# A change to a kernel

A Trainium2 kernel in raw Bass. Each change is traced through the code before it is run; then its result is given, and at the end why.

## The inputs

From the reference program:

~~~python
D_MODEL = 2048
BATCH = 1
SEQ = 256
DEPTH = 1
GRID_W = 64
N_META = 16
EPS = 1e-6
NEG_INF = -1e30
NA_HEADS = 8
NA_HEAD_DIM = 128
NA_WIN_ROWS = 8
NA_WIN_COLS = 16
NA_COL_BLOCK = 16
NA_KEY_COLS = NA_COL_BLOCK + NA_WIN_COLS
MLA_HEADS = 8
MLA_Q_RANK = 512
MLA_KV_RANK = 256
MLA_NOPE_DIM = 128
MLA_ROPE_DIM = 64
MLA_V_DIM = 128
MLA_QK_DIM = MLA_NOPE_DIM + MLA_ROPE_DIM
ROPE_THETA = 10000.0
Q_BLOCK = 128
D_FF = 5632
CONV_W = 3
NA_WIDTH = NA_HEADS * NA_HEAD_DIM
MLA_WIDTH = MLA_HEADS * MLA_V_DIM
D_MIX = NA_WIDTH + MLA_WIDTH
IN_COLS = 3 * NA_WIDTH + MLA_Q_RANK + MLA_KV_RANK + MLA_ROPE_DIM
IN_SPLITS = [NA_WIDTH, 2 * NA_WIDTH, 3 * NA_WIDTH, 3 * NA_WIDTH + MLA_Q_RANK, 3 * NA_WIDTH + MLA_Q_RANK + MLA_KV_RANK]
HEAD_DIM = 128
MOBA_HEADS = 8
MOBA_BLOCK = 256
MOBA_TOPK = 3
MOBA_Q_CHUNK = 32
SB_HEADS = 8
SB_Q_BLOCK = 128
POOL_WINDOWS = (2, 4, 8, 16)
POOL_GROUPS = len(POOL_WINDOWS)
POOL_GROUP = 256
POOL_WIDTH = POOL_GROUP * POOL_GROUPS
N_BRANCH = 3
def setup_inputs(seed=0):
    out = dict(first_inputs(seed))
    for name, value in second_inputs(seed + 1).items():
        if name != "x":
            out[name + "_2"] = value
    return out
def setup_inputs(seed=0):
    import zlib
    import numpy as np
    out = dict(_drawn_inputs(seed))
    spreads = {}
    factors = {'conv_b': 8.0,
     'norm_mix_2': 6.208,
     'norm_ffn_2': 17.829,
     'pool_scale_2': 8.0,
     'norm_final_2': 7.919,
     'rel_bias_2': 4.884}
    for name, (base, spread) in spreads.items():
        noise = np.random.default_rng([zlib.crc32(name.encode()), seed]).standard_normal(out[name].shape)
        drawn = base * np.exp(spread * noise) if base else spread * noise
        out[name] = __import__('jax').numpy.asarray(drawn.astype(out[name].dtype))
    for name, factor in factors.items():
        out[name] = (out[name] * factor).astype(out[name].dtype)
    return out
~~~

## The kernel

This version passes the check below. Parts that the changes do not touch are left out, as marked.

~~~python
from contextlib import ExitStack
import numpy as np
import concourse.bass as bass
from concourse import mybir
F32 = mybir.dt.float32
F32R = mybir.dt.float32r
ACT = mybir.ActivationFunctionType
ALU = mybir.AluOpType
AX_X = mybir.AxisListType.X
P = 128
D = 2048
DB = D // P
META = 16
SEQ = 256
L = META + SEQ
Q0 = META - 2
NQ = L - Q0
QT = 3
QR = NQ // QT
# ... lines 20 to 22 left out
HEADS = 8
EPS = 1e-6
NEG = -1e30
FF = 5632
FFB = FF // P
GRID = 64
ROWS = SEQ // GRID
RPR, RPW = 15, 2 * GRID - 1
ROPE = 64
# ... lines 32 to 34 left out
DISTS = 2 * SEQ - 1
COPIES = 32
BUCKETS = 32
# ... lines 38 to 45 left out
VEC_SIZES = dict(mix_g=DB, ffn_g=DB, conv_w=3 * FFB, conv_b=FFB, cq_g=CQB, ckv_g=CKVB, na_q_g=1,
                 na_k_g=1, q_nope_g=1, q_rope_g=1, k_nope_g=1, k_rope_g=1, out_g=DB, mix2_g=DB,
                 ffn2_g=DB, final_g=DB, pool_scale=HEADS)
VEC = {name: sum(list(VEC_SIZES.values())[:i]) for i, name in enumerate(VEC_SIZES)}
# ... lines 50 to 59 left out
def chunks_behind(at, j=0):
    return at.n + j if isinstance(at, At) else at.i * at.chunks + (at.first.n + j)
def groups_behind(at, per, j=0):
# ... lines 63 to 65 left out
        return at.past(chunks, groups)
    return Turn(at.first.past(chunks, groups), at.i, at.chunks, at.groups)
def slot_of(at, j):
    return (at.n + j if isinstance(at, At) else at.first.n + j) % RING
def loads_of_slot(at, j):
# ... lines 71 to 77 stand in the diff
    with ExitStack() as ctx:
        def sb(name, shape, dt=F32):
            return ctx.enter_context(nc.sbuf_tensor(name, shape, dt))
        def sem(name):
            return ctx.enter_context(nc.semaphore(name))
# ... lines 83 to 95 left out
        small = sb("small", [P, 4, 3])
# ... lines 97 to 103 left out
        def at(name, offset, shape, dt=F32):
            return nc.alloc_sbuf_tensor_at(name, shape, dt, offset=arena + offset)
# ... lines 106 to 123 left out
        vt = at("vt", T0 + 7616, [P, 3, P])
        sx = at("sx", T0 + 9152, [P, 3, L])
        pt = at("pt", T0 + 12416, [P, 3, NQ])
        sqr = at("sqr", T0 + 12416, [ROPE, L])
        qg = at("qg", T0 + 13504, [ROPE, L])
        osq = at("osq", T0 + 14592, [P, NQ])
        oq = at("oq", T0, [P, 4, NQ])
        mq = at("mq", T0, [P, 3, SEQ])
# ... lines 132 to 135 left out
        osq_na = at("osq_na", 38080, [P, NQ])
        spare = quads[:].rearrange("p a e n -> p (a e n)")
        sx_na = spare[:, 0:3 * L].rearrange("p (t n) -> p t n", t=3)
        pt_na = spare[:, 3 * L:3 * (L + NQ)].rearrange("p (t n) -> p t n", t=3)
        vt_na = spare[:, 3 * (L + NQ):3 * (L + NQ + P)].rearrange("p (t n) -> p t n", t=3)
        small_na = spare[:, 3 * (L + NQ + P):3 * (L + NQ + P) + 12].rearrange("p (k t) -> p k t", k=4)
        ss_na = rs_a
        dist = quad_a[0:HEADS].rearrange("p e n -> p (e n)")[:, 0:DISTS + 1]
        onehot_s = at("onehot_s", T0 + 2048, [BUCKETS, DISTS + 1])
# ... lines 145 to 151 stand in the diff
        qkvu = at("qkvu", 0, [P, 56, SEQ])
        yah = at("yah", 57344, [P, HEADS, SEQ], F32R)
        yal = at("yal", 65536, [P, HEADS, SEQ], F32R)
        ph = at("ph", 0, [P, HEADS, SEQ], F32R)
        pl = at("pl", 8192, [P, HEADS, SEQ], F32R)
# ... lines 157 to 166 left out
        invc = sb("invc", [P, 4, META])
# ... lines 168 to 174 left out
        acc = ctx.enter_context(nc.psum_tensor("acc", [P, 4, 512], F32))
        aux = ctx.enter_context(nc.psum_tensor("aux", [P, 4, 512], F32))
        cos_s, sin_s, kpe, kpe_sq = (tab[:, k, :] for k in range(4))
        kpe_g = quad_b[0:ROPE, 3, :]
        raw_landed = [sem(f"raw_landed{s}") for s in range(RING)]
        hi_ready, lo_ready = sem("hi_ready"), sem("lo_ready")
        chunk_used = sem("chunk_used")
        block_done = sem("block_done")
        bank_free = sem("bank_free")
        vec_landed, consts_landed, eps_ready = sem("vec_landed"), sem("consts_landed"), sem("eps_ready")
        h_landed = [sem(f"h_landed{q}") for q in range(4)]
        warm_ready = sem("warm_ready")
        xh_ready = sem("xh_ready")
        sq_ready, sq_used = sem("sq_ready"), sem("sq_used")
        x_ready = sem("x_ready")
        ss_ready, ss_sum, rs_ready = sem("ss_ready"), sem("ss_sum"), sem("rs_ready")
# ... lines 191 to 200 stand in the diff
        hg_ready, out_ready, stored = sem("hg_ready"), sem("out_ready"), sem("stored")
        STEPS = ("sqn", "sq", "sqa", "vc", "sums", "rs", "qk", "vtp", "vt", "scores", "sx", "exp", "p", "pt", "ptc", "ptd", "pv", "out", "done")
        S = {k: {s: sem(f"{k}_{s}") for s in STEPS} for k in ("na", "mla", "moba")}
        SB = {s: sem(f"sb_{s}") for s in ("copy", "z", "v", "zs", "ln", "sp", "cum", "u", "exp", "a", "pv", "out", "done")}
        class Att:
            def __init__(self, kind, rows, tiles, keys, key_rows, scale, sx, pt, vt, osq, small, ss):
                self.sx, self.pt, self.vt, self.osq, self.small, self.ss = sx, pt, vt, osq, small, ss
                self.kind, self.rows, self.tiles, self.keys, self.scale = kind, rows, tiles, keys, scale
# ... lines 209 to 214 stand in the diff
        AT_CQ = At()
        AT_CKV = AT_CQ.past(CD, 1)
        AT_QUP = AT_CKV.past(CD, 1)
        AT_KVUP = AT_QUP.past(6, 3)
        AT_QKV = AT_KVUP.past(4, 4)
# ... lines 220 to 234 left out
        NCONST = 3 * 16
        NA_DMAS = 7
# ... lines 237 to 241 left out
        def _(sp):
# ... lines 243 to 245 left out
            sp.dma_start(vec[:], vecs).then_inc(vec_landed, 16)
            def load_h(q):
                sp.dma_start(h[:, 4 * q:4 * q + 4, :], hT[:, 4 * q:4 * q + 4, :]).then_inc(h_landed[q], 16)
# ... lines 249 to 258 left out
            for dst, src in ((ones_s[:], ones), (ident_s[:], ident), (tab[:, 0:2, :], cos_sin)):
                sp.dma_start(dst, src).then_inc(consts_landed, 16)
# ... lines 261 to 264 left out
            for q in range(4):
                sp.wait_ge(out_ready, q + 1)
                sp.dma_start(out[:, 4 * q:4 * q + 4, :], h[:, 4 * q:4 * q + 4, META:L]).then_inc(stored, 16)
            sp.wait_ge(stored, 64)
        @block.gpsimd
        def _(pool):
            pool.dma_start(onehot_s[:], onehot).then_inc(dist_landed, 16)
            pool.dma_start(neg_s[:], neg).then_inc(dist_landed, 16)
            pool.dma_start(relT_s[:], relT).then_inc(dist_landed, 16)
            pool.dma_start(triu_s[:], triu).then_inc(tables_landed, 16)
            pool.dma_start(invc[:], inv_count).then_inc(tables_landed, 16)
            pool.wait_ge(dist_ready, 1)
# ... lines 277 to 285 stand in the diff
                    .then_inc(bias_landed, 16)
                for r in range(ROWS):
                    a = 0
                    while a < GRID:
                        q = r * GRID + a + 2
                        n = min(GRID - a, QR - q % QR)
                        src = bass.AP(rp.tensor, i * (RPR * GRID) + (a * HEADS * RPR + 7 - r) * GRID,
                                      [[HEADS * RPR * GRID, n], [GRID, ROWS], [1, GRID]])
# ... lines 294 to 301 stand in the diff
                pool.wait_ge(bias_free, i + (HEADS + 1))
                for t in range(2):
                    for p in range(0, P, COPIES):
                        pool.dma_start(bias2[p:p + COPIES, t, :],
                                       bass.AP(dist_dram.tensor, i * (DISTS + 1) + (SEQ - 1 - t * P - p),
                                               [[HEADS * (DISTS + 1) - 1, COPIES], [1, SEQ]])).then_inc(bias_landed, 16)
            pool.wait_ge(MOBA.s["done"], HEADS + 1)
            pool.dma_start(tril_s[:], tril).then_inc(tables_landed, 16)
            pool.wait_ge(bank_free, 4 + 4 * AT_MERGEA.g)
            pool.wait_ge(tables_landed, 48)
# ... lines 312 to 316 left out
            for g, w in enumerate(WINDOWS):
                u = qkvu[:, 6 * HEADS + 2 * g:6 * HEADS + 2 * g + 2, :]
                src, step = u, 1
                while step < w:
                    dst = pool_b[:] if step in (2, 8) else pool_a[:]
                    then(pool.tensor_copy(dst[:, :, 0:step], src[:, :, 0:step]))
                    then(pool.tensor_tensor(dst[:, :, step:SEQ], src[:, :, step:SEQ], src[:, :, 0:SEQ - step], ALU.add))
                    src, step = dst, 2 * step
                then(pool.tensor_tensor(src[:, :, 0:META], src[:, :, 0:META],
                                        invc[:, g, :].unsqueeze(1).to_broadcast([P, 2, META]), ALU.mult))
                then(pool.tensor_scalar(src[:, :, META:SEQ], src[:, :, META:SEQ], 1.0 / w, None, ALU.mult))
                then(pool.tensor_tensor(src, src, u, ALU.subtract))
                then(pool.tensor_copy(ph[:, 2 * g:2 * g + 2, :], src))
# ... lines 330 to 333 left out
        def _(act):
            def high_part(at, j):
# ... lines 336 to 339 left out
                act.activation(whi[:, slot_of(at, j), :], raw[:, slot_of(at, j), :], ACT.Copy).then_inc(hi_ready, 1)
            def high_parts(at, count, first=0):
                for j in range(first, count):
                    high_part(at, j)
            def inv_rms(dst, src, n_features, wait, wait_n, done):
                act.wait_ge(wait, wait_n)
                act.activation(dst, src, ACT.Ln, scale=1.0 / n_features, bias=eps_s[:, 0:1])
                act.drain()
                act.activation(dst, dst, ACT.Exp, scale=-0.5).then_inc(done, 1)
            def residual(at, b0, gain, cols, dst_cols, chunks, first=0, ahead=False):
                high_parts(at, chunks, first)
                if ahead:
                    high_part(shifted(at, chunks, 1), 0)
                for ob in range(4):
                    act.wait_ge(bank_free, groups_behind(at, 4, 4 + ob + 1))
                    if gain is not None:
                        act.activation(xh[:, bass.ds(b0 + ob, 1), dst_cols], h[:, bass.ds(b0 + ob, 1), cols],
                                       ACT.Copy, scale=vec[:, bass.ds(b0 + (VEC[gain] + ob), 1)])\
                            .then_inc(xh_ready, 1)
                n = cols.stop - cols.start
                act.activation(quad_b[:, :, 0:n], h[:, bass.ds(b0, 4), cols], ACT.Square).then_inc(sq_ready, 1)
            def exponentials(a, hd):
# ... lines 362 to 375 stand in the diff
            def outputs(a, hd, dst, gain):
                act.wait_ge(a.s["pv"], hd + 1)
                act.activation(flat(dst[:, bass.ds(hd, 1), 0:NQ]), aux[:, 3, 0:NQ], ACT.Copy,
                               scale=vec[:, bass.ds(hd + gain, 1)])
                act.activation(a.osq[:], aux[:, 3, 0:NQ], ACT.Square).then_inc(a.s["out"], 1)
            def mla_squares(hd):
                act.activation(sq2[:, 0, :], flat(qnope[:, bass.ds(hd, 1), :]), ACT.Square)
                act.activation(sq2[:, 1, :], flat(knope[:, bass.ds(hd, 1), :]), ACT.Square).then_inc(MLA.s["sqn"], 1)
                act.activation(vc[:], flat(vmla[:, bass.ds(hd, 1), :]), ACT.Copy)
            def mla_rope_squares(hd):
                act.activation(sqr[:], flat(qrope[:, bass.ds(hd, 1), :]), ACT.Square)
                act.activation(qg[:], flat(qrope[:, bass.ds(hd, 1), :]), ACT.Copy,
                               scale=vec[0:ROPE, VEC["q_rope_g"]:VEC["q_rope_g"] + 1]).then_inc(MLA.s["sq"], 1)
# ... lines 389 to 392 left out
            def na_values(hd):
                act.wait_ge(bank_free, 4 + 4 * (AT_QKV.g + 3 * (hd // 4) + 3))
                act.activation(vc_na[:], qkv[:, 2 * HEADS + hd, :], ACT.Copy).then_inc(NA.s["vc"], 1)
# ... lines 396 to 398 left out
            for q in range(4):
                act.wait_ge(h_landed[q], 16)
                for b in range(4 * q, 4 * q + 4):
                    act.activation(xh[:, b, :], h[:, b, :], ACT.Copy, scale=vec[:, VEC["mix_g"] + b:VEC["mix_g"] + b + 1])\
# ... lines 403 to 413 left out
            def latent(at, k0, blocks, gain, c0):
                act.wait_ge(bank_free, groups_behind(at, 4, 4 + 4))
                for k in range(blocks):
                    act.activation(lath[:, k0 + k, c0:L], quad_a[:, k, c0:L], ACT.Copy,
                                   scale=vec[:, gain + k:gain + k + 1])
                return act.activation(quad_b[:, 0:blocks, c0:L], quad_a[:, 0:blocks, c0:L], ACT.Square)
            high_parts(AT_CKV, 2)
            latent(AT_CQ, 0, CQB, VEC["cq_g"], Q0).then_inc(lat_hi, 1)
            high_parts(AT_CKV, 4, 2)
# ... lines 423 to 432 stand in the diff
                high_parts(AT_KVUP.past(g, g), 1)
            act.wait_ge(dist_ready, 1)
            act.wait_ge(bank_free, 4 + 4 * AT_QKV.g)
            mla_squares(0)
# ... lines 437 to 504 left out
            def ffn(start, turn0, k, before_silu):
                def turn(at, i, first):
# ... lines 507 to 512 left out
                    act.activation(acth[:, bass.ds(i * 4, 4), :], quad_a[:, :, 0:SEQ], ACT.Copy).then_inc(act_hi, 1)
# ... lines 514 to 526 left out
            with act.Fori(0, HEADS) as i:
                at = Turn(AT_IN2S, i, CD, 1)
                act.activation(mq[:], qkvu[:, 0:3 * HEADS, :].rearrange("p (s e) n -> p s e n", e=HEADS)
                               [:, :, bass.ds(i, 1), :].rearrange("p s e n -> p s (e n)"), ACT.Copy)\
                    .then_inc(MOBA.s["qk"], 1)
                for j in range(CD):
                    high_part(at, j)
                    if j == 0:
                        act.wait_ge(MOBA.s["scores"], i + 1)
                        act.activation(flat(vt[:, 0:2, :]), aux[:, 3, 0:2 * P], ACT.Copy).then_inc(MOBA.s["vt"], 1)
# ... lines 537 to 540 left out
                    elif j == 5:
                        act.wait_ge(MOBA.s["pv"], i + 1)
                        act.activation(flat(yah[:, bass.ds(i, 1), :]), aux[:, 3, 0:SEQ], ACT.Copy).then_inc(MOBA.s["out"], 1)
# ... lines 544 to 546 left out
            act.wait_ge(MOBA.s["done"], HEADS + 1)
            with act.Fori(0, 4) as i:
                at = Turn(AT_MERGEA, i, CD + CH, 2)
                for j in range(CD + CH):
# ... lines 551 to 556 left out
                    if step == 0:
                        act.wait_ge(SB["z"], hd + 1)
                        act.activation(flat(sbv[:]), aux[:, 1, 0:2 * P], ACT.Copy).then_inc(SB["v"], 1)
                        act.wait_ge(SB["zs"], hd + 1)
                        act.activation(sbl[:], sbz[:], ACT.Abs)
                        act.drain()
                        act.activation(sbl[:], sbl[:], ACT.Exp, scale=-1.0)
                        act.drain()
                        act.activation(sbl[:], sbl[:], ACT.Ln, bias=1.0).then_inc(SB["ln"], 1)
                    elif step == 3:
                        act.wait_ge(SB["u"], hd + 1)
                        act.activation(sbl[:], sbz[:], ACT.Exp).then_inc(SB["exp"], 1)
                    elif step == 5:
                        act.wait_ge(SB["pv"], hd + 1)
                        act.activation(flat(ych[:, bass.ds(hd, 1), :]), aux[:, 3, 0:SEQ], ACT.Copy).then_inc(SB["out"], 1)
# ... lines 572 to 587 left out
            for i in range(4):
# ... lines 589 to 595 left out
                act.activation(mh[:, 4 * i:4 * i + 4, :], msum[:, 4 * i:4 * i + 4, :], ACT.Copy).then_inc(m_hi, 1)
# ... lines 597 to 601 left out
            def times_final_g(b):
                act.activation(h[:, b, META:L], h[:, b, META:L], ACT.Copy,
                               scale=vec[:, VEC["final_g"] + b:VEC["final_g"] + b + 1]).then_inc(hg_ready, 1)
            for k in range(3):
                residual(AT_DOWN2.past(k * CF, k), 4 * k, None, slice(META, L), None, CF)
                act.drain()
# ... lines 608 to 612 left out
            for ob in range(4):
                act.wait_ge(bank_free, groups_behind(at, 4, 4 + ob + 1))
                act.activation(quad_b[:, ob, 0:SEQ], h[:, DB - 4 + ob, META:L], ACT.Square).then_inc(sq_ready, 1)
# ... lines 616 to 619 left out
        def _(dve):
# ... lines 621 to 625 left out
            def low_parts(at, count, first=0):
                for j in range(first, count):
                    low_part(at, j)
# ... lines 629 to 633 left out
            def times_rms(at, chunks, dst, cols, scale=None, rows=P):
                scale = rstd if scale is None else scale
# ... lines 636 to 640 left out
            def add_squares(n):
                for ob in range(4):
                    if ob:
                        dve.drain()
                    last = dve.tensor_tensor(ss[:, L - n:L], ss[:, L - n:L], quad_b[:, ob, 0:n], ALU.add)
                return last
            def residual(at, b0, chunks, gain, cols, dst_cols, xh0, sq0, scale=None, first=0, ahead=False):
                low_parts(at, chunks, first)
                n = cols.stop - cols.start
                for ob in range(4):
                    wait_block(at, chunks, ob)
                    src = acc[:, ob, 0:n]
                    if scale is not None:
                        dve.tensor_tensor(quad_a[:, ob, 0:n], src, scale[:, 0:n], ALU.mult)
                        dve.drain()
                        src = quad_a[:, ob, 0:n]
                    hb = flat(h[:, bass.ds(b0 + ob, 1), cols])
                    dve.tensor_tensor(hb, src, hb, ALU.add).then_inc(bank_free, 1)
# ... lines 659 to 662 left out
                for ob in range(4):
# ... lines 664 to 666 left out
                    dve.scalar_tensor_tensor(
                        flat(xl[:, bass.ds(b0 + ob, 1), dst_cols]), flat(h[:, bass.ds(b0 + ob, 1), cols]),
                        vec[:, bass.ds(b0 + (VEC[gain] + ob), 1)],
                        flat(xh[:, bass.ds(b0 + ob, 1), dst_cols]).bitcast(F32), ALU.mult, ALU.subtract)
                dve.wait_ge(sq_ready, sq0)
                add_squares(n).then_inc(x_ready, 1)
            def scaled_scores(a, hd, bias=None, bias_ready=None):
                R, T, K = a.rows, a.tiles, a.keys
                dve.wait_ge(a.s["scores"], hd + 1)
                if bias is None:
                    dve.tensor_reduce(a.small[0:R, 3, 0:T], aux[0:R, 0:T, 0:K], AX_X, ALU.max, negate=True)
                    dve.drain()
                    dve.tensor_scalar(a.small[0:R, 0, 0:T], a.small[0:R, 3, 0:T], a.scale, None, ALU.mult)\
# ... lines 680 to 697 stand in the diff
                dve.wait_ge(a.s["pt"], hd + 1)
                dve.tensor_copy(a.pt[0:KR2, 2, 0:a.nq], aux[0:KR2, 2, 0:a.nq]).then_inc(a.s["ptd"], 1)
            def outputs(a, hd, hi, lo, gain):
                dve.wait_ge(a.s["out"], hd + 1)
                dve.scalar_tensor_tensor(flat(lo[:, bass.ds(hd, 1), 0:NQ]), aux[:, 3, 0:NQ], vec[:, bass.ds(hd + gain, 1)],
                                         flat(hi[:, bass.ds(hd, 1), 0:NQ]).bitcast(F32), ALU.mult, ALU.subtract)
                dve.tensor_tensor(a.ss[:, Q0:L], a.ss[:, Q0:L], a.osq[:], ALU.add).then_inc(a.s["done"], 1)
            def rotated(dst, src):
                dve.drain()
                dve.tensor_tensor(dst[0:ROPE // 2], src[ROPE // 2:ROPE], sin_s[ROPE // 2:ROPE], ALU.mult)
                dve.tensor_tensor(dst[ROPE // 2:ROPE], src[0:ROPE // 2], sin_s[0:ROPE // 2], ALU.mult)
                dve.drain()
                dve.tensor_tensor(src, src, cos_s, ALU.mult)
                dve.drain()
                dve.tensor_tensor(dst, dst, src, ALU.add)
            def add_key_rope_squares(hd):
                dve.wait_ge(MLA.s["sqn"], hd + 1)
                dve.tensor_tensor(sq2[0:ROPE, 1, :], sq2[0:ROPE, 1, :], kpe_sq, ALU.add)
            def add_query_rope_squares(hd):
                dve.wait_ge(MLA.s["sq"], hd + 1)
                dve.tensor_tensor(sq2[0:ROPE, 0, :], sq2[0:ROPE, 0, :], sqr[:], ALU.add).then_inc(MLA.s["sqa"], 1)
            def mla_normed(hd):
                dve.wait_ge(MLA.s["rs"], hd + 1)
                dve.scalar_tensor_tensor(qn[:, 0:NQ], flat(qnope[:, bass.ds(hd, 1), Q0:L]),
                                         vec[:, VEC["q_nope_g"]:VEC["q_nope_g"] + 1], sq2[:, 0, Q0:L],
                                         ALU.mult, ALU.mult)
# ... lines 724 to 727 left out
                dve.drain()
                dve.tensor_tensor(qr[:, 0:NQ], sqr[:, Q0:L], sq2[0:ROPE, 0, Q0:L], ALU.mult)\
                    .then_inc(MLA.s["qk"], 1)
            def na_normed(hd):
                dve.wait_ge(NA.s["rs"], hd + 1)
                dve.scalar_tensor_tensor(qn_na[:, 0:NQ], qkv[:, hd, Q0:L],
                                         vec[:, VEC["na_q_g"]:VEC["na_q_g"] + 1], sq2_na[:, 0, Q0:L], ALU.mult, ALU.mult)
                dve.scalar_tensor_tensor(kn_na[:], qkv[:, HEADS + hd, :],
                                         vec[:, VEC["na_k_g"]:VEC["na_k_g"] + 1], sq2_na[:, 1, :], ALU.mult, ALU.mult)\
                    .then_inc(NA.s["qk"], 1)
# ... lines 738 to 742 left out
            dve.drain()
# ... lines 744 to 748 left out
            for q in range(4):
                for b in range(4 * q, 4 * q + 4):
                    dve.wait_ge(xh_ready, b + 1)
                    last = dve.scalar_tensor_tensor(xl[:, b, :], h[:, b, :],
                                                    vec[:, VEC["mix_g"] + b:VEC["mix_g"] + b + 1],
                                                    xh[:, b, :].bitcast(F32), ALU.mult, ALU.subtract)
# ... lines 755 to 766 left out
            times_rms(AT_CQ, CD, lambda ob: quad_a[:, ob, Q0:L], slice(Q0, L))
            dve.memset(ss[:], 0.0)
            low_parts(AT_CKV, 2)
            dve.wait_ge(lat_hi, 1)
            for k in range(CQB):
                last = dve.scalar_tensor_tensor(latl[:, k, Q0:L], quad_a[:, k, Q0:L],
                                                vec[:, VEC["cq_g"] + k:VEC["cq_g"] + k + 1],
                                                lath[:, k, Q0:L].bitcast(F32), ALU.mult, ALU.subtract)
            last.then_inc(lat_ready, 1)
            low_parts(AT_CKV, CD, 2)
            for k in range(CKVB):
                wait_block(AT_CKV, CD, k)
# ... lines 779 to 784 stand in the diff
                                                vec[:, VEC["ckv_g"] + k:VEC["ckv_g"] + k + 1],
                                                lath[:, CQB + k, :].bitcast(F32), ALU.mult, ALU.subtract)
# ... lines 787 to 795 stand in the diff
                for ob in range(4):
                    wait_block(at, 2, ob)
# ... lines 798 to 805 stand in the diff
                if g == 0:
                    dve.wait_ge(lat_rs, 2)
                times_rms(at, 1, lambda ob: (knope if g < 2 else vmla)[:, 4 * (g % 2) + ob, :], slice(0, L), rs_b)
            dve.wait_ge(dist_sum, 1)
            dve.tensor_tensor(dist, aux[0:HEADS, 0, 0:DISTS + 1], neg_s[:], ALU.add).then_inc(dist_ready, 1)
            dve.memset(ss_na[:], 0.0)
            for j in range(6 * CD):
                hd, step = j // 6, j % 6
                na = hd - 4
                def evict_group():
                    if j % CD == CD - 1:
                        half, part = divmod(j // CD, 3)
                        c0 = 0 if part else Q0
                        times_rms(AT_QKV.past(j - CD + 1, j // CD), CD,
                                  lambda ob: qkv[:, part * HEADS + 4 * half + ob, c0:L], slice(c0, L))
                if step == 0:
                    add_key_rope_squares(hd)
# ... lines 823 to 833 stand in the diff
                elif step == 2:
# ... lines 835 to 841 stand in the diff
                        probabilities(NA, na)
                    scaled_scores(MLA, hd)
                    low_part(AT_QKV, j)
                    evict_group()
# ... lines 846 to 849 left out
                    low_part(AT_QKV, j)
                else:
                    copy_transposed(MLA, hd)
                    if na >= 0:
# ... lines 854 to 870 stand in the diff
                copy_transposed(NA, hd)
                low_part(at, 3)
                if hd == 4:
                    dve.wait_ge(rs_ready, 2)
                    dve.memset(ss[:], 0.0)
# ... lines 876 to 885 stand in the diff
            dve.wait_ge(rs_ready, 3)
            residual(AT_OUTA, 0, CH, "ffn_g", slice(Q0, L), slice(Q0, L), lambda b: DB + b, 5, rs_a, 2, True)
            with dve.Fori(1, 4) as i:
                residual(Turn(AT_OUTA, i, CH, 1), i * 4, CH, "ffn_g", slice(Q0, L), slice(Q0, L),
                         lambda b: i * 4 + (DB + b), i + 5, rs_a, 1, True)
            dve.memset(quad_a[:, :, NQ:NQ + 1], 0.0)
            def ffn(start, turn0, k, conv):
                c0 = Q0 if conv else META
                nt = L - c0
                def turn(at, i, done=0):
                    low_parts(at, CD, done)
                    dve.wait_ge(rs_ready, k)
                    times_rms(at, CD, lambda ob: (quad_a if conv else quad_b)[:, ob, 0:nt], slice(c0, L))
                    dve.drain()
                    if conv:
                        for tap in range(3):
                            low_part(shifted(at, CD, 1), tap)
                            if tap:
                                dve.drain()
                            for ob in range(4):
                                w = vec[:, bass.ds(i * 4 + (VEC["conv_w"] + tap * FFB + ob), 1)]
                                src = quad_a[:, ob, 1 + tap:1 + tap + SEQ]
                                if tap == 0:
                                    last = dve.tensor_scalar(quad_b[:, ob, 0:SEQ], src, w,
                                                             vec[:, bass.ds(i * 4 + (VEC["conv_b"] + ob), 1)],
                                                             ALU.mult, ALU.add)
                                else:
                                    last = dve.scalar_tensor_tensor(quad_b[:, ob, 0:SEQ], src, w, quad_b[:, ob, 0:SEQ],
# ... lines 914 to 922 left out
                    dve.drain()
# ... lines 924 to 947 left out
            with dve.Fori(0, HEADS) as i:
                at = Turn(AT_IN2S, i, CD, 1)
                for j in range(CD):
# ... lines 951 to 955 left out
                    elif j == 5:
                        dve.wait_ge(MOBA.s["out"], i + 1)
                        dve.tensor_tensor(flat(yal[:, bass.ds(i, 1), :]), aux[:, 3, 0:SEQ],
                                          flat(yah[:, bass.ds(i, 1), :]).bitcast(F32), ALU.subtract)\
                            .then_inc(MOBA.s["done"], 1)
# ... lines 961 to 963 left out
            def branch(at, i, gate_n, dst):
                dve.wait_ge(gate_out, gate_n)
                for ob in range(4):
                    wait_block(at, CH, ob)
                    dve.tensor_tensor(dst(ob), acc[:, ob, 0:SEQ], quad_a[:, ob, 0:SEQ], ALU.mult).then_inc(bank_free, 1)
            dve.wait_ge(tables_landed, 48)
            with dve.Fori(0, 4) as i:
                start = Turn(AT_MERGEA, i, CD + CH, 2)
                for j in range(CD + CH):
# ... lines 973 to 978 left out
                    if step == 0:
                        dve.wait_ge(SB["z"], hd + 1)
                        dve.tensor_scalar(sbz[:], aux[:, 0, 0:SBN], float(P) ** -0.5, None, ALU.mult).then_inc(SB["zs"], 1)
                    elif step == 1:
                        dve.wait_ge(SB["ln"], hd + 1)
                        dve.scalar_tensor_tensor(sbs[:], sbz[:], 0.0, sbl[:], ALU.max, ALU.add)
                        dve.drain()
# ... lines 986 to 989 left out
                        dve.drain()
# ... lines 991 to 1011 left out
            with dve.Fori(0, 4) as i:
                for b in range(2):
# ... lines 1014 to 1019 left out
                    dve.drain()
# ... lines 1021 to 1034 left out
            for q in range(4):
                dve.wait_ge(hg_ready, 4 * q + 4)
                hq = h[:, 4 * q:4 * q + 4, META:L]
# ... lines 1038 to 1040 left out
        def _(pe):
            def chunk(at, j, chunks, x_hi, x_lo, n, blocks=4, width=P, row=GC, per_chunk=2, halfway=None):
                slot = slot_of(at, j)
                pe.wait_ge(lo_ready, chunks_behind(at, j + 1))
                for ob in range(blocks):
# ... lines 1046 to 1051 left out
                    for t in range(per_chunk):
                        c = t * row + ob * width
                        hi, lo = whi[:, slot, c:c + w], wlo[:, slot, c:c + w]
                        kt = j * per_chunk + t
                        pe.matmul(dst, hi, x_hi(kt), start=kt == 0, stop=False)
                        pe.matmul(dst, hi, x_lo(kt), start=False, stop=False)
                        last = pe.matmul(dst, lo, x_hi(kt), start=False, stop=kt == chunks * per_chunk - 1)
# ... lines 1059 to 1072 left out
                        pe.wait_ge(x_ready, x0 + j // 2 + 1)
                    chunk(at, j, CD, x_hi, x_lo, n)
                    if j == CD - 3:
                        token_sums(x_ready, x0 + 4)
            def transpose_probabilities(a, hd):
# ... lines 1078 to 1083 stand in the diff
            def weigh_values(a, hd):
                pe.wait_ge(a.s["ptc"], hd + 1)
# ... lines 1086 to 1092 stand in the diff
                for kt, k, nk in tiles:
                    last = pe.transpose(aux[0:nk, 3, kt * P:kt * P + P], src[:, k:k + nk], ident_s[:])
                return last
            def x1(t):
                return lambda kt: t[:, kt, :]
            def x2(t):
                return lambda kt: t[:, kt, 0:SEQ]
            def xq(t):
                return lambda kt: t[:, kt, 0:NQ]
            def xtail(t):
                return lambda kt: t[:, kt, Q0:L]
# ... lines 1104 to 1120 left out
            for j in range(CD):
# ... lines 1122 to 1126 left out
                if j == CD - 2:
                    pe.wait_ge(consts_landed, NCONST)
# ... lines 1129 to 1151 left out
            def mla_sums(hd):
# ... lines 1153 to 1156 left out
                transpose_values(vc, MLA.kt).then_inc(MLA.s["sums"], 1)
# ... lines 1158 to 1174 left out
            def na_values(hd):
                pe.wait_ge(NA.s["vc"], hd + 1)
                pe.wait_ge(NA.s["done"], hd + 1)
                transpose_values(vc_na, NA.kt).then_inc(NA.s["vtp"], 1)
            for j in range(6 * CD):
# ... lines 1180 to 1189 left out
                elif step == 1 and na >= 0:
                    pe.wait_ge(MLA.s["rs"], hd + 1)
                    na_scores(na)
                    pe.wait_ge(MLA.s["vt"], hd + 1)
                    na_values(na)
                elif step == 2:
                    if na >= 0:
                        pe.wait_ge(NA.s["sx"], na + 1)
# ... lines 1198 to 1228 left out
            for j in range(CH):
# ... lines 1230 to 1232 left out
                chunk(AT_OUTA, j, CH, xq(mixah), xq(mixal), NQ)
            with pe.Fori(1, 4) as i:
                group(Turn(AT_OUTA, i, CH, 1), CH, xq(mixah), xq(mixal), NQ)
            def ffn(start, c0, c1, n, x0):
                def turn(at, first):
                    xs = (lambda kt: xh[:, kt, c0:c0 + n], lambda kt: xl[:, kt, c0:c0 + n], n)
                    norm_in_first_group(at, *xs, x0) if first else group(at, CD, *xs)
                    group(shifted(at, CD, 1), CD, lambda kt: xh[:, kt, c1:c1 + SEQ], lambda kt: xl[:, kt, c1:c1 + SEQ],
# ... lines 1241 to 1248 left out
            ffn(AT_FFN, Q0, META, NQ, 8)
# ... lines 1250 to 1253 left out
            with pe.Fori(0, HEADS) as i:
                at = Turn(AT_IN2S, i, CD, 1)
                for j in range(CD):
                    chunk(at, j, CD, x2(xh), x2(xl), SEQ)
# ... lines 1258 to 1265 stand in the diff
                    elif j == 5:
                        weigh_values(MOBA, i)
            pe.wait_ge(tables_landed, 48)
            pe.wait_ge(MOBA.s["done"], HEADS + 1)
# ... lines 1270 to 1333 left out
def _chunks(w, c0, c1, rows=2, width=GC):
# ... lines 1335 to 1339 left out
def _layout(inputs):
# ... lines 1341 to 1385 left out
    stream.append(np.zeros((RING, P, CE), np.float32))
    wts = np.concatenate(stream)
    def column(a, n=P):
        c = np.zeros((P, 1), np.float32)
        c[:n, 0] = a
        return c
    cols = dict(
# ... lines 1393 to 1398 left out
        out_g=np.concatenate([_blocks(f["na_out_g"], HEADS), _blocks(f["mla_out_g"], HEADS)], axis=1),
# ... lines 1400 to 1402 left out
    vecs = np.concatenate([cols[k] for k in VEC_SIZES], axis=1)
    tokens = np.concatenate([f["meta_tokens"], f["x"][0]], axis=0)
    hT = tokens.T.reshape(DB, P, L).transpose(1, 0, 2)
    rpb = f["na_rpb"][0]
# ... lines 1407 to 1413 stand in the diff
    i = np.arange(P)
    half = ROPE // 2
# ... lines 1416 to 1427 stand in the diff
    bucket = np.where(dist < 16, np.maximum(dist, 0), np.minimum(large, BUCKETS - 1))
    onehot = np.zeros((BUCKETS, DISTS + 1), f4)
    causal = dist >= 0
    onehot[bucket[causal], np.arange(DISTS)[causal]] = 1
    neg = np.zeros((HEADS, DISTS + 1), f4)
    neg[:, :DISTS][:, ~causal] = NEG
# ... lines 1434 to 1442 stand in the diff
    from concourse.bass_utils import run_bass_kernel_spmd
    nc = bacc.Bacc("TRN2", target_bir_lowering=False, num_devices=1)
    given = _layout(inputs)
    arrays, args = {}, []
    for name in _ARGS:
        a = np.ascontiguousarray(given[name])
        arrays[f"in_{name}"] = a
        args.append(nc.dram_tensor(f"in_{name}", a.shape, F32, kind="ExternalInput").ap())
    out = nc.dram_tensor("out_T", (P, DB, SEQ), F32, kind="ExternalOutput").ap()
    build(nc, *args, out)
    r = run_bass_kernel_spmd(nc, [arrays], core_ids=[0])
    got = np.asarray(r.results[0]["out_T"])
    return np.ascontiguousarray(got.transpose(2, 1, 0).reshape(1, SEQ, D))
~~~

## The check

Each version is built for the chip and then run in the instruction-level simulator with its race detector on. The run must end, and the outputs must be finite and agree with the reference within bounds. A version can fail by a data race, a semaphore race, a deadlock, NaN or inf, wrong values, a read of memory that it has not written, or a refusal by the build. The simulator fills memory that was never written with NaN and refuses most reads of bytes that still belong to an earlier tile.

## Change 1, to the kernel above

~~~diff
--- before.py
+++ after.py
@@ -71,7 +71,7 @@
     if isinstance(at, At):
         return (at.n + j) // RING + 1
     return at.i * (at.chunks // RING) + ((at.first.n + j) // RING + 1)
-def build(nc, hT, wts, vecs, ident, ones, tril, triu, cos_sin, rp, meta_b, na_mask, relT, onehot,
+def build(nc, hT, wts, vecs, ident, ones, tril, triu, cos_sin, rp, meta_b, relT, onehot,
           neg, inv_count, out):
     NCH = wts.shape[0]
     dist_dram = nc.dram_tensor("distances", (COPIES, HEADS, DISTS + 1), F32, kind="Internal").ap()
@@ -145,7 +145,6 @@
         neg_s = at("neg_s", T0 + 4096, [HEADS, DISTS + 1])
         relT_s = at("relT_s", T0 + 6144, [BUCKETS, HEADS])
         bias = at("bias", 26112, [P, 3, L])
-        mask_s = at("mask_s", 29376, [P, 3, L])
         bias2 = at("bias2", T0 + 4352, [P, 2, SEQ])
         acth = at("acth", 0, [P, FFB, SEQ], F32R)
         actl = at("actl", FFB * SEQ * 4, [P, FFB, SEQ], F32R)
@@ -191,10 +190,10 @@
         lat_hi, lat_ready, lat_sum, lat_rs = sem("lat_hi"), sem("lat_ready"), sem("lat_sum"), sem("lat_rs")
         silu_in, silu_out = sem("silu_in"), sem("silu_out")
         act_hi, act_ready = sem("act_hi"), sem("act_ready")
-        bias_landed, bias_masked, bias_free = sem("bias_landed"), sem("bias_masked"), sem("bias_free")
+        bias_landed, bias_free = sem("bias_landed"), sem("bias_free")
         dist_landed, dist_sum, dist_ready, dist_stored = (
             sem("dist_landed"), sem("dist_sum"), sem("dist_ready"), sem("dist_stored"))
-        mask_landed, tables_landed = sem("mask_landed"), sem("tables_landed")
+        tables_landed = sem("tables_landed")
         pool_step, pool_ready = sem("pool_step"), sem("pool_ready")
         yb_hi, gate_out = sem("yb_hi"), sem("gate_out")
         m_sum, m_hi, m_ready = sem("m_sum"), sem("m_hi"), sem("m_ready")
@@ -209,6 +208,12 @@
                 self.nq = rows * tiles
                 self.kt = [(k // key_rows, k, min(key_rows, keys - k)) for k in range(0, keys, key_rows)]
                 self.s = S[kind]
+                self.spans = [(t + 1) * rows if kind == "moba" else keys for t in range(tiles)]
+            def whole(self):
+                return len(set(self.spans)) == 1
+            def parts(self):
+                return [(slice(0, self.tiles), self.keys)] if self.whole() else \
+                    [(slice(t, t + 1), n) for t, n in enumerate(self.spans)]
         NA = Att("na", QR, QT, L, KR, float(P) ** -0.5, sx_na, pt_na, vt_na, osq_na, small_na, ss_na)
         MLA = Att("mla", QR, QT, L, KR, float(MLA_QK) ** -0.5, sx, pt, vt, osq, small, ss)
         MOBA = Att("moba", P, SEQ // P, SEQ, P, float(P) ** -0.5, sx, pt, vt, osq, small, ss)
@@ -277,9 +282,9 @@
             pool.dma_start(dist_dram.rearrange("c h d -> h c d"), dist.unsqueeze(1).to_broadcast([HEADS, COPIES, DISTS + 1]))\
                 .then_inc(dist_stored, 16)
             pool.wait_ge(chunk_used, AT_QKV.n)
-            pool.dma_start(mask_s[0:QR], na_mask).then_inc(mask_landed, 16)
-            pool.memset(bias[:], 0.0).then_inc(bias_free, 1)
-            pool.wait_ge(mask_landed, 16)
+            pool.memset(bias[:], 0.0)
+            pool.drain()
+            pool.memset(bias[0:2, 0, META:L], NEG).then_inc(bias_free, 1)
             with pool.Fori(0, HEADS) as i:
                 pool.wait_ge(bias_free, i + 1)
                 pool.dma_start(bias[0:QR, :, 0:META], bass.AP(meta_b.tensor, i * META, [[0, QR], [0, 3], [1, META]]))\
@@ -294,8 +299,6 @@
                         dst = bias[q % QR:q % QR + n, q // QR, META:L].rearrange("p (r c) -> p r c", c=GRID)
                         pool.dma_start(dst, src).then_inc(bias_landed, 16)
                         a += n
-                pool.wait_ge(bias_landed, i * (16 * NA_DMAS) + 16 * NA_DMAS)
-                pool.tensor_tensor(bias[0:QR], bias[0:QR], mask_s[0:QR], ALU.add).then_inc(bias_masked, 1)
             pool.wait_ge(dist_stored, 16)
             pool.wait_ge(chunk_used, AT_IN2.n + 1)
             with pool.Fori(0, HEADS) as i:
@@ -362,14 +365,20 @@
                 act.wait_ge(a.s["sx"], hd + 1)
                 src, scale = (aux, a.scale) if a is MLA else (a.sx, 1.0)
                 for t in range(a.tiles):
-                    last = act.activation(a.sx[0:a.rows, t, 0:a.keys], src[0:a.rows, t, 0:a.keys], ACT.Exp,
+                    n = a.spans[t]
+                    last = act.activation(a.sx[0:a.rows, t, 0:n], src[0:a.rows, t, 0:n], ACT.Exp,
                                           bias=a.small[0:a.rows, 0, t:t + 1], scale=scale,
                                           accum_out=a.small[0:a.rows, 1, t:t + 1])
                 last.then_inc(a.s["exp"], 1)
             def copy_transposed(a, hd):
                 act.wait_ge(a.s["pt"], hd + 1)
                 r = a.kt[0][2]
-                act.activation(a.pt[0:r, 0:2, 0:a.nq], aux[0:r, 0:2, 0:a.nq], ACT.Copy).then_inc(a.s["ptc"], 1)
+                if a.whole():
+                    act.activation(a.pt[0:r, 0:2, 0:a.nq], aux[0:r, 0:2, 0:a.nq], ACT.Copy).then_inc(a.s["ptc"], 1)
+                    return
+                for kt, k, nk in a.kt:
+                    last = act.activation(a.pt[0:nk, kt, k:a.nq], aux[0:nk, kt, k:a.nq], ACT.Copy)
+                last.then_inc(a.s["ptc"], 1)
             def copy_values_transposed(a):
                 act.activation(flat(a.vt[0:KR, 0:2, :]), aux[0:KR, 3, 0:2 * P], ACT.Copy)
                 act.activation(a.vt[0:KR2, 2, :], aux[0:KR2, 3, 2 * P:3 * P], ACT.Copy).then_inc(a.s["vt"], 1)
@@ -423,10 +432,11 @@
             inv_rms(rs_a[:, Q0:L], aux[:, 3, Q0:L], CQB * P, lat_sum, 1, lat_rs)
             for j in range(4, CD):
                 high_part(AT_CKV, j)
+            high_parts(AT_QUP, 2)
             latent(AT_CKV, CQB, CKVB, VEC["ckv_g"], 0)
             act.activation(kpe_g, kpe, ACT.Copy, scale=vec[0:ROPE, VEC["k_rope_g"]:VEC["k_rope_g"] + 1])
             act.activation(kpe_sq, kpe, ACT.Square).then_inc(lat_hi, 1)
-            for g in range(3):
+            for g in range(1, 3):
                 high_parts(AT_QUP.past(2 * g, g), 2)
             inv_rms(rs_b[:], aux[:, 3, 0:L], CKVB * P, lat_sum, 2, lat_rs)
             for g in range(4):
@@ -680,18 +690,21 @@
                         .then_inc(a.s["sx"], 1)
                     return
                 dve.wait_ge(*bias_ready)
-                dve.scalar_tensor_tensor(a.sx[0:R, 0:T, 0:K], aux[0:R, 0:T, 0:K], a.scale, bias[0:R, 0:T, 0:K],
-                                         ALU.mult, ALU.add).then_inc(bias_free, 1)
+                for t, n in a.parts():
+                    last = dve.scalar_tensor_tensor(a.sx[0:R, t, 0:n], aux[0:R, t, 0:n], a.scale, bias[0:R, t, 0:n],
+                                                    ALU.mult, ALU.add)
+                last.then_inc(bias_free, 1)
                 dve.drain()
-                dve.tensor_reduce(a.small[0:R, 0, 0:T], a.sx[0:R, 0:T, 0:K], AX_X, ALU.max, negate=True)\
-                    .then_inc(a.s["sx"], 1)
+                for t, n in a.parts():
+                    last = dve.tensor_reduce(a.small[0:R, 0, t], a.sx[0:R, t, 0:n], AX_X, ALU.max, negate=True)
+                last.then_inc(a.s["sx"], 1)
             def probabilities(a, hd):
                 R, T, K = a.rows, a.tiles, a.keys
                 dve.wait_ge(a.s["exp"], hd + 1)
                 dve.reciprocal(a.small[0:R, 2, 0:T], a.small[0:R, 1, 0:T])
                 dve.drain()
-                for t in range(T):
-                    last = dve.tensor_scalar(a.sx[0:R, t, 0:K], a.sx[0:R, t, 0:K], a.small[0:R, 2, t:t + 1], None,
+                for t, n in enumerate(a.spans):
+                    last = dve.tensor_scalar(a.sx[0:R, t, 0:n], a.sx[0:R, t, 0:n], a.small[0:R, 2, t:t + 1], None,
                                              ALU.mult)
                 last.then_inc(a.s["p"], 1)
             def copy_transposed(a, hd):
@@ -779,6 +792,7 @@
                 dve.tensor_tensor(quad_a[:, k, :], acc[:, k, 0:L], rstd[:], ALU.mult).then_inc(bank_free, 1)
             wait_block(AT_CKV, CD, 3)
             dve.tensor_tensor(kpe, acc[0:ROPE, 2, 0:L], rstd[0:ROPE, :], ALU.mult).then_inc(bank_free, 2)
+            low_parts(AT_QUP, 2)
             dve.wait_ge(lat_hi, 2)
             for k in range(CKVB):
                 last = dve.scalar_tensor_tensor(latl[:, CQB + k, :], quad_a[:, k, :],
@@ -787,9 +801,13 @@
             last.then_inc(lat_ready, 1)
             for g in range(3):
                 at = AT_QUP.past(2 * g, g)
-                low_parts(at, 2)
                 if g == 0:
                     dve.wait_ge(lat_rs, 1)
+                else:
+                    low_parts(at, 2)
+                if g == 1:
+                    dve.wait_ge(consts_landed, NCONST)
+                    rotated(kpe, kpe_g)
                 if g < 2:
                     times_rms(at, 2, lambda ob: qnope[:, 4 * g + ob, Q0:L], slice(Q0, L), rs_a)
                     continue
@@ -798,8 +816,6 @@
                     dve.tensor_tensor(qrope[:, 2 * ob, Q0:L], acc[0:ROPE, ob, 0:NQ], rs_a[0:ROPE, Q0:L], ALU.mult)
                     dve.tensor_tensor(qrope[:, 2 * ob + 1, Q0:L], acc[ROPE:P, ob, 0:NQ], rs_a[ROPE:P, Q0:L], ALU.mult)\
                         .then_inc(bank_free, 1)
-            dve.wait_ge(consts_landed, NCONST)
-            rotated(kpe, kpe_g)
             for g in range(4):
                 at = AT_KVUP.past(g, g)
                 low_parts(at, 1)
@@ -823,11 +839,14 @@
                     if hd:
                         outputs(MLA, hd - 1, mixbh, mixbl, VEC["out_g"] + HEADS)
                     add_query_rope_squares(hd)
+                    if na >= 0:
+                        rotated(sqr[:], qg[:])
                     low_part(AT_QKV, j)
                     if na >= 0:
                         na_normed(na)
                 elif step == 1:
-                    rotated(sqr[:], qg[:])
+                    if na < 0:
+                        rotated(sqr[:], qg[:])
                     low_part(AT_QKV, j)
                     evict_group()
                     mla_normed(hd)
@@ -835,7 +854,7 @@
                     if na == 0:
                         dve.wait_ge(dist_stored, 16)
                     if na >= 0:
-                        scaled_scores(NA, na, bias, (bias_masked, na + 1))
+                        scaled_scores(NA, na, bias, (bias_landed, (na + 1) * 16 * NA_DMAS))
                     low_part(AT_QKV, j)
                 elif step == 3:
                     if na >= 0:
@@ -854,17 +873,21 @@
                         outputs(NA, na, mixah, mixal, VEC["out_g"])
                     low_part(AT_QKV, j)
                     evict_group()
+            def add_to_h(hd):
+                hq = h[:, 4 * (hd - 4):4 * (hd - 3), Q0:L]
+                dve.tensor_tensor(hq, hq, oq[:], ALU.add)
             for hd in range(4, HEADS):
                 at = AT_OUTB.past((hd - 4) * CH, hd - 4)
                 if hd == 4:
                     outputs(MLA, HEADS - 1, mixbh, mixbl, VEC["out_g"] + HEADS)
                     dve.drain()
                     dve.sem_inc(ss_ready, 1)
-                else:
+                na_normed(hd)
+                if hd > 4:
                     outputs(NA, hd - 1, mixah, mixal, VEC["out_g"])
-                na_normed(hd)
+                    add_to_h(hd - 1)
                 low_part(at, 0)
-                scaled_scores(NA, hd, bias, (bias_masked, hd + 1))
+                scaled_scores(NA, hd, bias, (bias_landed, (hd + 1) * 16 * NA_DMAS))
                 low_part(at, 1)
                 probabilities(NA, hd)
                 low_part(at, 2)
@@ -876,10 +899,8 @@
                 for ob in range(4):
                     wait_block(at, CH, ob)
                     dve.tensor_tensor(oq[:, ob, :], acc[:, ob, 0:NQ], rs_b[:, 0:NQ], ALU.mult).then_inc(bank_free, 1)
-                dve.drain()
-                hq = h[:, 4 * (hd - 4):4 * (hd - 3), Q0:L]
-                dve.tensor_tensor(hq, hq, oq[:], ALU.add)
             outputs(NA, HEADS - 1, mixah, mixal, VEC["out_g"])
+            add_to_h(HEADS - 1)
             dve.drain()
             dve.sem_inc(ss_ready, 1)
             low_parts(AT_OUTA, 2)
@@ -1078,6 +1099,8 @@
                 pe.wait_ge(a.s["p"], hd + 1)
                 for t in range(a.tiles):
                     for kt, k, nk in a.kt:
+                        if k >= a.spans[t]:
+                            continue
                         last = pe.transpose(aux[0:nk, kt, t * a.rows:(t + 1) * a.rows], a.sx[0:a.rows, t, k:k + nk],
                                             ident_s[0:a.rows, 0:a.rows])
                 last.then_inc(a.s["pt"], 1)
@@ -1086,7 +1109,8 @@
                 if len(a.kt) > 2:
                     pe.wait_ge(a.s["ptd"], hd + 1)
                 for kt, k, nk in a.kt:
-                    last = pe.matmul(aux[:, 3, 0:a.nq], a.vt[0:nk, kt, :], a.pt[0:nk, kt, 0:a.nq], start=kt == 0,
+                    q = 0 if a.whole() else k
+                    last = pe.matmul(aux[:, 3, q:a.nq], a.vt[0:nk, kt, :], a.pt[0:nk, kt, q:a.nq], start=kt == 0,
                                      stop=kt == len(a.kt) - 1)
                 last.then_inc(a.s["pv"], 1)
             def transpose_values(src, tiles):
@@ -1258,8 +1282,8 @@
                     if j == 0:
                         pe.wait_ge(MOBA.s["qk"], i + 1)
                         pe.wait_ge(MOBA.s["done"], i + 1)
-                        for t in range(2):
-                            pe.matmul(aux[:, t, 0:SEQ], mq[:, 0, t * P:(t + 1) * P], mq[:, 1, :], start=True, stop=True)
+                        for t, n in enumerate(MOBA.spans):
+                            pe.matmul(aux[:, t, 0:n], mq[:, 0, t * P:(t + 1) * P], mq[:, 1, 0:n], start=True, stop=True)
                         transpose_values(mq[:, 2, :], MOBA.kt).then_inc(MOBA.s["scores"], 1)
                     elif j == 3:
                         transpose_probabilities(MOBA, i)
@@ -1407,7 +1431,10 @@
     rows = np.zeros((HEADS, RPR, RPW), rpb.dtype)
     lo = GRID - 1 - (rpb.shape[2] // 2)
     rows[:, :, lo:lo + rpb.shape[2]] = rpb
-    rp = np.stack([rows[:, :, GRID - 1 - c:2 * GRID - 1 - c] for c in range(GRID)])
+    c = np.arange(GRID)
+    start = np.clip(c - 8, 0, GRID - 16)[:, None]
+    seen = (c[None] >= start) & (c[None] < start + 16)
+    rp = np.stack([np.where(seen[k], rows[:, :, GRID - 1 - k:2 * GRID - 1 - k], np.float32(NEG)) for k in range(GRID)])
     return dict(hT=hT, wts=wts, vecs=vecs, rp=rp, meta_b=f["na_meta_bias"][0], relT=f["rel_bias_2"].T, **_constants())
 def _constants():
     f4 = np.float32
@@ -1416,12 +1443,6 @@
     sign = np.where(np.arange(ROPE) < half, 1, -1)[:, None]
     inv = (f4(10000.0) ** (-np.arange(0, ROPE, 2, dtype=f4) / f4(ROPE))).astype(f4)
     ang = np.concatenate([inv, inv])[:, None] * np.arange(L, dtype=f4)[None, :]
-    c = np.arange(GRID)
-    start = np.clip(c - 8, 0, GRID - 16)
-    seen = (c[None] >= start[:, None]) & (c[None] < start[:, None] + 16)
-    mask = np.zeros((NQ, L), f4)
-    mask[2:, META:] = np.where(np.tile(seen, (ROWS, ROWS)), 0.0, NEG)
-    mask[:2, META:] = NEG
     dist = SEQ - 1 - np.arange(DISTS)
     nf = np.maximum(dist, 1).astype(f4)
     large = 16 + (np.log(nf / f4(16)) / f4(np.log(2048 / 16)) * f4(16)).astype(np.int32)
@@ -1434,9 +1455,9 @@
     count = np.minimum(np.arange(META)[None] + 1, np.array(WINDOWS)[:, None]).astype(f4)
     return dict(ident=np.eye(P, dtype=f4), ones=np.ones((P, P), f4), tril=(i[:, None] > i[None]).astype(f4),
                 triu=(i[:, None] < i[None]).astype(f4), cos_sin=np.stack([np.cos(ang), np.sin(ang) * sign], axis=1).astype(f4),
-                na_mask=mask.reshape(QT, QR, L).transpose(1, 0, 2), onehot=onehot, neg=neg,
+                onehot=onehot, neg=neg,
                 inv_count=np.broadcast_to(f4(1) / count, (P, len(WINDOWS), META)))
-_ARGS = ("hT", "wts", "vecs", "ident", "ones", "tril", "triu", "cos_sin", "rp", "meta_b", "na_mask", "relT",
+_ARGS = ("hT", "wts", "vecs", "ident", "ones", "tril", "triu", "cos_sin", "rp", "meta_b", "relT",
          "onehot", "neg", "inv_count")
 def kernel(**inputs):
     import concourse.bacc as bacc
~~~

### Trace

1. The diff, in order.
- `build` and `_ARGS` drop `na_mask`. `mask_s`, `bias_masked` and `mask_landed` go.
- `Att` gains `spans`, `whole`, `parts`: MOBA spans are [128, 256]; the others hold equal entries.
- gpsimd: two memsets with a drain, no mask add, no per-head wait on `bias_landed`.
- ACT: `exponentials` and `copy_transposed` use spans. `high_parts(AT_QUP, 2)` moves before `latent(AT_CKV...)`.
- DVE: `scaled_scores` and `probabilities` by parts; `low_parts(AT_QUP, 2)` moves up; `rotated(kpe, kpe_g)` moves to g == 1; `rotated(sqr, qg)` moves to step 0 when na >= 0; NA waits on `bias_landed`; `na_normed(hd)` goes before `outputs(NA, hd - 1)`; the add into `h` is delayed into `add_to_h`, and its `dve.drain()` goes.
- PE: transposes, value matmuls and MOBA scores shortened.
- Host: `rp` carries NEG.

2. Is every bias element still right? NQ = 258, QR = 86. r=0 gives q=2, n=64. r=1 gives n=20, then n=44. r=2 gives n=42, then n=22. r=3 gives q=194, 194 % 86 = 22, n=64. That is six DMAs plus the meta one, so 7 = `NA_DMAS`. Queries 2..257 are covered; queries 0 and 1 take NEG from `bias[0:2, 0, META:L]`, and no DMA names those rows in columns META:L. `seen[k]` broadcasts over the key column, and all four rows lie in the window, so `np.where(seen[k], ...)` reproduces the old mask.

3. Can `bias_landed` be met by other increments? Head i issues 7 × 16 = 112 after `bias_free` >= i + 1. The second memset gives 1, and DVE adds 1 per head read. Head 1's DMAs need 2, after head 0's read; DVE waits for 112, 224, and at head 7 for 896. The bias2 loop starts at `bias_free` 9. The counts separate the heads. The first memset is fenced by `pool.drain()`, and the second carries the increment that gpsimd waits on.

4. Does the mask's removal drop a wait that protected something? `mask_landed` protected only `mask_s`, and `bias_masked` is replaced by the DMA count. `pool.wait_ge(chunk_used, AT_QKV.n)` still stands before the memset of `bias`.

5. MOBA, tile 0: scores go to `aux[:, 0, 0:128]`; tile 1 uses `aux[:, 1, 0:256]`. DVE reads exactly these through slices (0:1, 128) and (1:2, 256). The reduce output `small[0:R, 0, t]` is [128, 1]. Exp, scaling and transposes follow the same spans. Transposes fill bank 0 columns 0:256 and bank 1 columns 128:256; ACT copies 0:256 and 128:256. No unwritten column is read.

6. Value matmul: kt=0 writes `aux[:, 3, 0:256]` with start; kt=1 writes columns 128:256 without it. The Trainium skill's PSUM page says such a matmul adds where the bit is set, and kt=0 set those bits. Columns 0:128 need only kt=0, because the second key tile lies above the diagonal. `last_mm` has no observable effect, by that same page. The values hold.

7. Do the moved `AT_QUP` parts form a cycle? ACT makes its `high_part` calls for CKV 4..7, then for QUP 0 and 1, before `latent` waits on `bank_free`. DVE frees CKV's banks, then asks for QUP's high parts, which ACT makes without that bank wait. Both sides keep the chunk order. The body of `high_part` is left out in part; the printed order shows no loop.

8. `rotated(kpe, kpe_g)` at g == 1 follows `dve.wait_ge(lat_hi, 2)`, so ACT has finished with `kpe`; `consts_landed` is waited for just before. `rotated(sqr, qg)` follows `add_query_rope_squares`, whose `sq` wait covers both tiles, and `rotated` starts with a drain before overwriting `sqr`. `mla_normed` drains before reading it.

9. Can `na_normed(hd)` before `outputs(NA, hd - 1)` hang? It waits for `NA.s["rs"]` at hd + 1. If PE's NA sums waited for `done`, there would be a cycle. That code is left out; the printed `na_values` has its own `done` wait, after the scores. Nothing printed closes a cycle.

10. `add_to_h(hd - 1)` reads `oq`. The writer ends the previous trip: `dve.tensor_tensor(oq[:, ob, :], acc[:, ob, 0:NQ], ...).then_inc(bank_free, 1)`. The removed lines had `dve.drain()` directly between that and the add. Take hd = 5: writes of `oq` for head 4, then `na_normed(5)` (a wait and two instructions), then `outputs(NA, 4)` (a wait and two instructions), then `dve.tensor_tensor(hq, hq, oq[:], ALU.add)`. Neither printed helper contains a drain.

11. Does a wait in between order it? `out` for head 4 follows PV, which needs `p`, `ptc`, `ptd` of head 4, all stemming from DVE work before the `oq` writes. `rs` for head 5 could cover them only if ACT or PE had waited on those `bank_free` increments. No printed chain leads from the `oq` writes to the read.

12. Does queue order close it? The Vector page warns that a same-engine read after write is not made safe by the automatic flush; it also measured that one intervening DVE op removed the stale read. So silicon would probably return right values, but that is a timing observation and not a semaphore or drain. The kernel itself drains at a similar distance: in `ffn`, `low_part` and several tap instructions separate writes of `quad_b` from its reads, yet `if tap: dve.drain()` stands there.

13. Last trip: `outputs(NA, HEADS - 1, ...)`, then `add_to_h(HEADS - 1)`, with the drain only after it. The same gap, with two instructions between. The overwrite of `oq` in the next trip is safe, since `scaled_scores` drains before it.

14. Weighing: bias, spans, the causal matmul and the moved rotations close on printed lines. Step 9 is only a possibility behind hidden code. The unfenced `oq` write and read occur on every schedule, first at hd = 5. The forecast is a data race on `oq`; the remaining doubt is whether the detector accepts the intervening Vector instructions as order.

Verdict before the run: it fails with a data race (chance of passing: 36 in 100).

### Result

The version failed with a data race.

~~~text
RaceCondition: Single-core race (core 0)
READ(oq_72) without proper synchronization with prior op WRITE(oq_72) which is DVE instruction #401, but this READ is only synchronized with DVE instructions through #398.
Prior Instruction I-3872 : DVE TensorTensor wait:S[block_done]>=46 out=[dt.float32@oq_72_set:[[1032, 128], [1, 258]]] in=[dt.float32@acc_set:[[2048, 128], [1, 258]], dt.float32@rs_b_set:[[272, 128], [1, 258]]] op=AluOpType.mult  update:S[bank_free]++1
Current Instruction I-3885 : DVE TensorTensor out=[dt.float32@h_set+14:[[4352, 128], [272, 4], [1, 258]]] in=[dt.float32@h_set+14:[[4352, 128], [272, 4], [1, 258]], dt.float32@oq_72_set:[[1032, 128], [1, 1032]]] op=AluOpType.add 
~~~

## Trying a fix

Steps 10 and 13 found it. DVE #401, I-3872, writes `oq` block 0 after `block_done` 46; I-3885 is the add at `h_set+14`, blocks 0 to 3 from column Q0: `add_to_h(4)`. It is covered through #398 only. A drain inside the helper serves both callers.

~~~diff
--- before.py
+++ after.py
@@ -875,4 +875,5 @@
                     evict_group()
             def add_to_h(hd):
+                dve.drain()
                 hq = h[:, 4 * (hd - 4):4 * (hd - 3), Q0:L]
                 dve.tensor_tensor(hq, hq, oq[:], ALU.add)
~~~

The drain stands after all four writes of `oq` and directly before the add, for heads 4 to 7, so the read is ordered at both calls. It waits on no semaphore, changes no count and takes no space, so it can close no cycle. The remaining doubt is a second fault later in the run, such as the shortened MOBA tiles, which the first run may not have reached; their ranges agree on the printed lines. Chance of passing: 86 in 100.

The patched version passed the check.

The run confirms that the fault is gone and that the rest of change 1, the shortened MOBA tiles included, passes; the patched version was not run on a chip. The patch cures the fault with real ordering at both calls. It puts the removed drain back at the add's new place; the add stays delayed. No other printed place needs the same mend.

## Why change 1 failed

The race detector counts a Vector read of bytes that an earlier Vector instruction wrote as ordered only if something synchronises the two; this rule comes from the message. In the old kernel `dve.drain()` stood directly between the writes of `oq` and the add into `h`.

On a chip (not run) stale data is unlikely. The Trainium skill's Vector page says queue order does not make such a read safe, but measured that one intervening Vector operation removes the stale read. Four stand between the last write and the add, two after the loop. That is measurement, not a guarantee.

The trace in hindsight. Step 10 decided it, and it holds: it found the removed drain and counted two instructions in `na_normed` and two in `outputs` on the new path. Step 11 found no wait that covers the `oq` writes, which the message confirms. Steps 2 and 3 recount correctly: 6 + 1 = 7 DMAs, 112 per head, 896 at head 7.

Step 9 rested on left-out lines. The patched version keeps that order and its run ended, so no hang arises there in the simulator. Step 7 also leaned on a partly hidden `high_part`; the same run settles that doubt. The detector question left open in step 14 is answered: intervening Vector instructions did not count as order.

To carry over. When a read is moved later on the Vector engine and the `drain` before it disappears, look for a drain, or a semaphore wait that traces back to the write or to a Vector instruction after it, on the new path. Instructions in between, and waits that rest on older work, do not satisfy the race detector.
